# A change to a kernel

A Trainium2 kernel in Tile. Each change is traced through the code before it is run; then its result is given, and at the end why.

## The inputs

From the reference program:

~~~python
D_MODEL = 1024
BATCH = 1
SEQ = 256
DEPTH = 2
EPS = 1e-6
HEAD_DIM = 64
A_Q_HEADS = 8
A_KV_HEADS = 2
A_GROUP = A_Q_HEADS // A_KV_HEADS
WINDOW = 128
N_BUCKETS = 32
MAX_DISTANCE = 128
B_HEADS = 8
B_DK = 64
B_DV = 64
B_CONV = 4
CHUNK = 64
A_Q_W = A_Q_HEADS * HEAD_DIM
A_KV_W = A_KV_HEADS * HEAD_DIM
B_QK_W = B_HEADS * B_DK
B_V_W = B_HEADS * B_DV
B_QKV_W = 2 * B_QK_W + B_V_W
AB_SIZES = (A_Q_W, A_KV_W, A_KV_W, B_QKV_W, B_V_W, B_HEADS, B_HEADS)
AB_IN = sum(AB_SIZES)
AB_OUT = A_Q_W + B_V_W
LRU_WIDTH = D_MODEL
LRU_BLOCKS = 8
LRU_BW = LRU_WIDTH // LRU_BLOCKS
LRU_CONV = 4
LRU_C = 8.0
SC_WIDTH = D_MODEL // 2
SC_CONV = 3
CD_SIZES = (LRU_WIDTH, LRU_WIDTH, SC_WIDTH, SC_WIDTH, SC_WIDTH)
CD_IN = sum(CD_SIZES)
CD_OUT = LRU_WIDTH + SC_WIDTH
D_FF = 2816
N_EXPERTS = 8
TOP_K = 2
D_FF_EXPERT = 3584
N_EVEN = (DEPTH + 1) // 2
N_ODD = DEPTH // 2
kernel_name = 'hybrid_swa_deltanet_rglru_shortconv_moe'
~~~

The reference program's inputs, by name, type and shape:

~~~text
x: float32 [1, 256, 1024]
c: float32 [1, 1024]
rel_bias: float32 [32, 8]
ada_w: float32 [2, 1024, 6144]
ada_b: float32 [2, 6144]
norm_mix_w: float32 [2, 1024]
norm_ffn_w: float32 [2, 1024]
final_norm_w: float32 [1024]
ab_w_in: float32 [1, 1024, 2832]
attn_sinks: float32 [1, 8]
dn_conv_w: float32 [1, 4, 1536]
dn_a_log: float32 [1, 8]
dn_dt_bias: float32 [1, 8]
dn_norm_w: float32 [1, 64]
ab_w_out: float32 [1, 1024, 1024]
ffn_w_gate: float32 [1, 1024, 2816]
ffn_w_up: float32 [1, 1024, 2816]
ffn_w_down: float32 [1, 2816, 1024]
cd_w_in: float32 [1, 1024, 3584]
lru_conv_w: float32 [1, 4, 1024]
lru_conv_b: float32 [1, 1024]
lru_gate_a_w: float32 [1, 8, 128, 128]
lru_gate_a_b: float32 [1, 1024]
lru_gate_x_w: float32 [1, 8, 128, 128]
lru_gate_x_b: float32 [1, 1024]
lru_lambda: float32 [1, 1024]
sconv_w: float32 [1, 3, 512]
cd_w_out: float32 [1, 1536, 1024]
moe_router_w: float32 [1, 1024, 8]
moe_router_b: float32 [1, 8]
moe_w_gate: float32 [1, 8, 1024, 3584]
moe_w_up: float32 [1, 8, 1024, 3584]
moe_w_down: float32 [1, 8, 3584, 1024]
~~~

## The kernel

This version passes the check below. Parts that the changes do not touch are left out, as marked.

~~~python
import itertools
from contextlib import ExitStack
import numpy as np
import concourse.bass as bass
import concourse.tile as tile
from concourse import mybir
F32 = mybir.dt.float32
F32R = mybir.dt.float32r
BF16 = mybir.dt.bfloat16
I32 = mybir.dt.int32
AF = mybir.ActivationFunctionType
ALU = mybir.AluOpType
AX = mybir.AxisListType
PSUM = bass.MemoryType.PSUM
P = 128
T = 256
D = 1024
# ... lines 18 to 20 left out
NE = 8
NCH = FFE // 512
ORDER = 'qqqvqvvvkkaagaagttgttttttg'
PUMP = [8, 1, 3, 3, 4, 4, 0]
NF = 4
HALF = 64
# ... lines 27 to 35 stand in the diff
for _k, _n in COLS.items():
    COFF[_k] = (_o, _o + _n)
    _o += _n
NCOL = _o
CONSTS = dict(ident=128, stri=128, slot=128, rev8=8, ones=128,
# ... lines 41 to 47 left out
def shape_constants():
# ... lines 49 to 53 left out
    def put(name, a):
        out[:, KOFF[name][0]:KOFF[name][1]] = a
    put('ident', p == f)
    put('bones', p // 64 == f // 64)
    put('tri64', (p // 64 == f // 64) & (p <= f))
    put('stri', p < f)
    put('id64', s == c64)
    put('mneg', np.where(s <= c64, 0.0, -1e30))
    put('m8d', (s // 8 == c64 // 8) & (s < c64))
    put('mb8', (s // 16 == c64 // 16) & (s // 8 < c64 // 8))
# ... lines 64 to 70 stand in the diff
    return out
def t5_bucket(dist):
    import math
    d = np.maximum(dist, 0)
    large = 16 + (np.log(np.maximum(d, 1) / 16) / math.log(128 / 16) * 16).astype(np.int32)
    return np.where(d < 16, d, np.minimum(large, 31)).astype(np.int32)
def layout(i):
    f = {k: np.asarray(v) for k, v in i.items()}
    A = {}
    A['x'] = f['x'].reshape(2, P, D).transpose(1, 0, 2)
# ... lines 81 to 127 left out
class K:
# ... lines 129 to 136 left out
    def kc(self, name):
        a, b = KOFF[name]
        return self.konst[:, a:b] if b <= NKEEP else self.konst0[:, a - NKEEP:b - NKEEP]
    def late(self):
        nc, A = self.nc, self.A
# ... lines 142 to 152 stand in the diff
        a, b = src.shape[1:]
        for i in range(n):
            z = slice(a * b // n * i, a * b // n * (i + 1))
            self.nc.sync.dma_start(t[:, z], src.rearrange("p a b -> p (a b)")[:, z])
        return t[:, :a * b].rearrange("p (a b) -> p a b", a=a)
    def split(self, src):
        a, b = src.shape[1:]
# ... lines 160 to 163 left out
        hv = hi[:, :a * b].rearrange("p (a b) -> p a b", a=a)
        lv = lo[:, :a * b].rearrange("p (a b) -> p a b", a=a)
        self.nc.scalar.copy(hv, src)
# ... lines 167 to 172 left out
    def halves(self, src, by):
# ... lines 174 to 181 left out
        mm(ps, lh, rh, start=first, stop=False)
        mm(ps, lh, rl, start=False, stop=False)
        mm(ps, ll, rh, start=False, stop=last)
    def ada_col(self, l, j, dst, plus1):
        nc = self.nc
        for u in range(4):
            raw = self.raw(self.A['adaw'][l * 24 + j * 4 + u])
            for h in range(2):
                q = 2 * u + h
                junk = self.ap.tile([P, D], BF16, name="ajunk", bufs=1)
                nc.vector.scalar_tensor_tensor(junk, raw[:, h], 1.0, self.crow, op0=ALU.mult, op1=ALU.mult,
                                               accum_out=dst[:, q:q + 1])
# ... lines 194 to 219 left out
            ps = self.psm.tile([P, 4, P], F32, name="ms")
            for q in range(4):
                nc.tensor.transpose(ps[:, q], v[:, h * 4 + q:h * 4 + q + 1].to_broadcast([P, P]), self.kc('ident'))
            nc.scalar.copy(dst[:, h * 512:h * 512 + 512], ps.rearrange("p q c -> p (q c)"))
    def table(self, f, after):
        self.nc.scalar.activation(self.dum, after, f, bias=self.one, scale=0.0)
    def rstd(self, pool, junk=None):
        nc = self.nc
        ss = pool.tile([P, 4], F32, name="ss")
        for t in range(2):
            for h in range(2):
                hs = slice(h * 512, h * 512 + 512)
                j = pool.tile([P, 512], F32, name="junk", tag="cv", bufs=2) if junk is None else junk
                nc.scalar.activation(j, self.x[:, t, hs], AF.Square, accum_out=ss[:, 2 * t + h:2 * t + h + 1])
        r = pool.tile([P, 2], F32, name="rstd")
        nc.vector.tensor_tensor(r, ss[:, 0:4:2], ss[:, 1:4:2], op=ALU.add)
        nc.scalar.activation(r, r, AF.Sqrt, bias=self.eps, scale=1.0 / D)
        nc.vector.reciprocal(r, r)
        return r
# ... lines 239 to 256 left out
                nc.tensor.transpose(ps[:, t * P:(t + 1) * P], xs[t][:, k * P:(k + 1) * P], self.kc('ident'))
# ... lines 258 to 267 left out
            ps = self.psp.tile([P, 2, T], F32, name="pj", bufs=3)
# ... lines 269 to 276 left out
        hs = slice(h * 512, h * 512 + 512)
# ... lines 278 to 287 left out
        nc.scalar.activation(e, a, AF.Exp, scale=-1.0)
# ... lines 289 to 299 left out
    def mixer_ab(self, xT, wk, g1, Ac2, shc2):
        nc, A = self.nc, self.A
        kc = self.kc
        ident, bones = kc('ident'), kc('bones')
# ... lines 304 to 310 left out
            cv = wk.tile([P, 4, T], F32, name="cv", tag=tag, bufs=2 if tag == "cv" else 1)
# ... lines 312 to 346 left out
            ps = self.psp.tile([P, 512], F32, name="pj", bufs=3)
# ... lines 348 to 367 left out
        for _ in gk:
# ... lines 369 to 377 left out
                ps = self.psp.tile([P, 2, 256], F32, name="pj", bufs=3)
# ... lines 379 to 390 left out
        oT = []
# ... lines 392 to 408 left out
                pm = pms[kv, t] = wk.tile([P, 4, nk], F32, name="pm", tag=f"pm{t}")
                for i2 in range(0, 4, 2):
                    lg = self.psp.tile([P, 2, nk], F32, name="pj", bufs=3)
# ... lines 412 to 434 left out
                pT = wk.tile([P, 2, 4, P], F32, name="pT", bufs=1)
                for s in range(t + 1):
                    pp = self.psp.tile([P, 4, P], F32, name="pj", bufs=3)
# ... lines 438 to 440 left out
                po = self.psp.tile([P, 4, P], F32, name="pj", bufs=3)
# ... lines 442 to 533 left out
        for hh, ps in enumerate(pair(kn, kn)):
# ... lines 535 to 624 left out
        def turn(src, dsts):
            for t in range(2):
                kt = cb()
                for hp in range(4):
                    nc.tensor.transpose(kt.rearrange("p (q e) d -> p q (e d)", e=2)[:, hp],
                                        src[:, hp, t * P:(t + 1) * P], ident)
                for dst, v in dsts:
                    nc.vector.tensor_tensor(dst[:, t].rearrange("p q (e d) -> p (q e) d", e=2), kt,
                                            v[:, t * 8:t * 8 + 8, None].to_broadcast(H3), op=ALU.mult)
# ... lines 634 to 642 left out
        for hh, ps in enumerate(pair(kn, qn)):
# ... lines 644 to 686 left out
        Sd, last = None, None
# ... lines 688 to 711 left out
                S = wk.tile([P, 4, 64], F32, name="S", tag="S", bufs=4)
# ... lines 713 to 729 left out
        nc.vector.tensor_scalar(self.sp4, self.softplus_small(wk, nl, [P, 8], "sl"), 4.0, None, op0=ALU.mult)
        oThi, oTlo = oT
        for t in range(2):
# ... lines 733 to 735 left out
            ss = wk.tile([P, 8], F32, name="oss", bufs=2)
# ... lines 737 to 743 left out
            for b in range(4):
                nc.tensor.transpose(ps[:, b], of[:, b * P:(b + 1) * P], ident)
            ts_ = slice(t * P, (t + 1) * P)
            nc.scalar.copy(oThi[:, 4:8, ts_], ps)
            nc.vector.tensor_tensor(oTlo[:, 4:8, ts_], ps, oThi[:, 4:8, ts_].bitcast(F32), op=ALU.subtract)
        self.ada_row(0, 2, g1)
        self.fine = False
        accs = [self.psp.tile([P, 512], F32, name="pj", bufs=3) for _ in range(3)]
        accs.append(self.psm.tile([P, 512], F32, name="ms"))
        steps = self.out_proj('abo', 4, oT, g1, wk, accs)
        for i in range(4):
            if i == 2:
                self.fine = False
            if i == 2:
                self.ada_col(0, 4, Ac2, self.col('nf', 0, 8))
# ... lines 759 to 765 stand in the diff
            self.mm3(accs[t * 2 + h], (oT[0][:, k, ts_], oT[1][:, k, ts_]), (hv[:, 0, hs], lv[:, 0, hs]),
                     k == 0, k == nblk * 2 - 1)
        for b in range(nblk - 1):
            for kk, (hv, lv) in self.halves(self.A[name][b], 'k'):
                for t in range(2):
                    for h in range(2):
                        part(b * 2 + kk, t, h, hv, lv)
            yield
        ws = list(self.halves(self.A[name][nblk - 1], 'k'))
        for t in range(2):
            for h in range(2):
# ... lines 777 to 782 stand in the diff
        with tc.tile_pool(name="psd", bufs=1, space=PSUM, reuse_waits="tile") as psd, \
                tc.tile_pool(name="psg", bufs=3, space=PSUM, reuse_waits="tile") as psg:
            accs = [psd.tile([P, 512], F32, name=f"dn{i}") for i in range(4)]
            pend = None
            def down(hT, src, s):
                dn = self.split(src)
                for t in range(2):
                    ts_ = slice(t * P, (t + 1) * P)
                    for h in range(2):
                        hs = slice(h * 512, h * 512 + 512)
                        self.mm3(accs[t * 2 + h], (hT[0][:, ts_], hT[1][:, ts_]), (dn[0][:, 0, hs], dn[1][:, 0, hs]),
                                 s == 0, s == 21)
            for c in range(11):
                gu = [self.raw(A['fgu'][c, g]) for g in range(2)]
                rd = self.raw(A['fdn'][c])
                for s in range(2):
                    ps = psg.tile([P, 2, T], F32, name="gu")
                    cs = slice(s * P, (s + 1) * P)
                    for gi in range(2):
                        hv, lv = self.split(gu[gi][:, :, cs])
                        for k in range(8):
                            self.mm3(ps[:, gi], (hv[:, k], lv[:, k]), (xT[0][:, k], xT[1][:, k]), k == 0, k == 7)
                    hs_ = wk.tile([P, T], F32, name="hs", bufs=2)
# ... lines 806 to 809 left out
                    hl = wk.tile([P, T], F32R, name="hlo", bufs=2)
# ... lines 811 to 822 left out
    def mixer_cd(self, xT, oT, wk):
# ... lines 824 to 826 left out
        tt = wk.tile([P, 8, T], F32, name="lt", tag="lt")
        ii = wk.tile([P, 8, T], F32, name="li", tag="li")
        W2 = [P, 2, T]
        def run(b0, n, sink):
            for _ in self.proj_chan([A['cdw'][b0 + v] for v in range(n)], xT, sink):
                if b0 >= 8:
                    pump()
# ... lines 834 to 894 left out
        def put(k0, full):
            nc.scalar.copy(oh[:, k0:k0 + 2], full)
            nc.vector.tensor_tensor(ol[:, k0:k0 + 2], full, oh[:, k0:k0 + 2].bitcast(F32), op=ALU.subtract)
# ... lines 898 to 914 left out
        def yc_sink(u, ps):
# ... lines 916 to 918 left out
            put(2 * u, gy)
        for _ in between:
            pass
        run(4, 4, yc_sink)
        self.table(AF.Sqrt, oh[:, 7, 0:1].bitcast(F32))
        return oh, ol
    def route_weights(self, pool):
        nc = self.nc
        self.rw = pool.tile([P, 8, 8], F32, name="rw")
        nc.scalar.dma_start(self.rw, self.A['rw'])
        self.arw = pool.tile([P, 8, 8], F32, name="arw")
        nc.vector.tensor_tensor(self.arw, self.rw, self.A2c[:, :, None].to_broadcast([P, 8, 8]), op=ALU.mult)
        ps = self.psm.tile([P, 512], F32, name="ms")
        for k in range(8):
# ... lines 933 to 972 stand in the diff
        cand = lg
        for i in range(2):
            nc.vector.tensor_reduce(m[:, i], cand, axis=AX.X, op=ALU.max)
            sc = wk.tile(S, F32, name="score")
            nc.vector.tensor_tensor(sc, cand, m[:, i, :, None].to_broadcast(S), op=ALU.is_equal)
            nc.vector.tensor_tensor(sc, sc, rev, op=ALU.mult)
            ix = wk.tile([P, 2], F32, name="ix")
            nc.vector.tensor_reduce(ix, sc, axis=AX.X, op=ALU.max)
            nc.vector.tensor_tensor(sel[:, i], rev, ix[:, :, None].to_broadcast(S), op=ALU.is_equal)
# ... lines 982 to 989 stand in the diff
        nc.tensor.matmul(ps[:, 16:32], kc('ones'), mf, start=True, stop=True)
        nc.tensor.matmul(ps[:, 0:16], kc('stri'), mf, start=True, stop=True)
        tot = wk.tile(S, F32, name="tot")
        nc.vector.tensor_copy(tot, ps[:, 16:32].rearrange("p (t e) -> p t e", t=2))
        cnt = wk.tile([P, 8], F32, name="cnt")
        nc.vector.tensor_tensor(cnt, tot[:, 0], tot[:, 1], op=ALU.add)
        Q = [P, 8, 8]
        r8 = kc('rev8')
# ... lines 998 to 1000 left out
        nc.vector.tensor_tensor(ge, key[:, :, None].to_broadcast(Q), key[:, None, :].to_broadcast(Q), op=ALU.is_ge)
        nge = wk.tile([P, 8], F32, name="nge")
        nc.vector.tensor_reduce(nge, ge, axis=AX.X, op=ALU.add)
        perm = wk.tile(Q, F32, name="perm")
        nc.vector.tensor_tensor(perm, nge[:, None, :].to_broadcast(Q), r8[:, :, None].to_broadcast(Q), op=ALU.is_equal)
        pe = wk.tile(Q, F32, name="pe")
        nc.vector.tensor_tensor(pe, perm, r8[:, None, :].to_broadcast(Q), op=ALU.mult)
        ie = wk.tile([P, 8], F32, name="ie")
# ... lines 1009 to 1018 stand in the diff
            nc.vector.tensor_tensor(w, src[:, :, None, :].to_broadcast(R), perm[:, None].to_broadcast(R), op=ALU.mult)
# ... lines 1020 to 1029 stand in the diff
        self.table(AF.Silu, e[:, 0:1])
        w = wk.tile([P, 2], F32, name="w1")
        nc.vector.tensor_scalar(w, e, 1.0, None, op0=ALU.add)
        nc.vector.reciprocal(w, w)
        nc.vector.tensor_tensor(e, e, w, op=ALU.mult)
        gate = wk.tile(S, F32, name="gate")
        nc.vector.tensor_tensor(gate, sel[:, 0], w[:, :, None].to_broadcast(S), op=ALU.mult)
        nc.vector.tensor_tensor(sel[:, 1], sel[:, 1], e[:, :, None].to_broadcast(S), op=ALU.mult)
        nc.vector.tensor_tensor(gate, gate, sel[:, 1], op=ALU.add)
        self.gate = placed(gate, 2, "gatep")
        cntf = placed(cnt[:, None, :], 1, "cntp")[:, 0]
# ... lines 1041 to 1043 left out
        nc.vector.tensor_copy(ex[:, 0:NF], cntf[:, 0:NF])
        nc.vector.tensor_scalar(ex[:, NF:], cntf[:, NF:], float(P - HALF), None, op0=ALU.add)
        nc.vector.tensor_reduce(over[:, 8:9], ex, axis=AX.X, op=ALU.max)
        cnti = self.mp.tile([P, 9], I32, name="cnti")
        nc.vector.tensor_copy(cnti, over)
        self.cnti = cnti
        self.g2h = self.mp.tile([P, 512], F32, name="g2h")
# ... lines 1051 to 1121 stand in the diff
        nc.scalar.copy(pT, ps[:, 0:T])
        gs = wk.tile([P, 1], F32, name="gs" + half, bufs=2)
        nc.vector.tensor_copy(gs, ps[:, 256:257])
        X[e] += [pT, gs]
    def moe(self, wk, psg, psd):
# ... lines 1127 to 1136 stand in the diff
        X = {}
# ... lines 1138 to 1143 stand in the diff
            return CAP[chunks[i][0]] == HALF
        def unit(name, i, a):
            u = len(units)
            units.append((name, i, a))
# ... lines 1148 to 1151 left out
        def load(u):
            while len(pend) <= u:
                name, i, a = units[len(pend)]
                e, c = chunks[i]
                src = A[name][bass.ds(self.expert[e], 1), c, a].rearrange("e p k f -> p (e k) f")
                pend.append(self.raw(src, n=2 if len(units) - len(pend) <= 2 else 1))
# ... lines 1158 to 1167 left out
        def proj(name, i):
            e = chunks[i][0]
            for a in range(2):
                for s, j in enumerate(unit(name, i, a)):
                    def step(j=j, a=a, s=s):
                        if a + s == 0:
                            gu[name, i] = psg.tile([P, 512], F32, name="gu")
                        if half(i):
                            w, xf = part(j), X[e][0]
                            for k in range(2):
                                kk = a * 4 + s * 2 + k
# ... lines 1179 to 1182 left out
                        hv, lv = parts.pop(j)
                        xh, xl = X[e][:2]
# ... lines 1185 to 1221 left out
        def turn(i):
            h = st[i]
            ps = self.psp.tile([P, 4, P], F32, name="ms")
            for q in range(2 if half(i) else 4):
                nc.tensor.transpose(ps[:, q], h[:, q * P:(q + 1) * P], ident)
            yield
            if half(i):
                st[i] = wk.tile([P, 2, P], F32, name="hq", bufs=1)
                nc.scalar.copy(st[i], ps[:, 0:2])
                return
            hh = wk.tile([P, 4, P], F32R, name="hh", bufs=1)
            nc.scalar.copy(hh, ps)
            yield
            hl = wk.tile([P, 4, P], F32R, name="hl", bufs=1)
            nc.vector.tensor_tensor(hl, ps, hh.bitcast(F32), op=ALU.subtract)
            st[i] = (hh, hl)
        def scatter(e):
# ... lines 1239 to 1243 left out
            if CAP[e] == HALF:
# ... lines 1245 to 1252 left out
                for t in range(2):
                    for h in range(2):
                        z = slice(h * HALF, h * HALF + HALF)
                        ps = self.psp.tile([P, 512], F32, name="ms")
# ... lines 1257 to 1259 left out
                        xt = self.x[:, t, h * 512:h * 512 + 512]
# ... lines 1261 to 1265 left out
            for h in range(2):
# ... lines 1267 to 1271 left out
                nc.vector.tensor_tensor(yl, y, yh.bitcast(F32), op=ALU.subtract)
                yield
                if h == 0:
                    y = scale(acc[e][1], self.g2[:, 512:])
                    yield
                for t in range(2):
                    ps = self.psp.tile([P, 512], F32, name="ms")
                    nc.tensor.matmul(ps, pT[:, t * P:(t + 1) * P], yh, start=True, stop=False)
                    nc.tensor.matmul(ps, pT[:, t * P:(t + 1) * P], yl, start=False, stop=True)
                    yield
                    nc.vector.tensor_tensor(self.x[:, t, z], self.x[:, t, z], ps, op=ALU.add)
                    yield
        def spread(gen, ts):
# ... lines 1285 to 1291 stand in the diff
            if i:
                t = len(steps) - 1
                spread(turn(i - 1), (t, t + 1, t + 1) if i < n else (t - 2, t - 2, t - 2))
            if i < n:
# ... lines 1296 to 1300 left out
            if i:
                e, c = chunks[i - 1]
                down(i - 1)
                t = len(steps) - 1
                if c == NCH - 1 and i < n:
                    spread(scatter(e), [t + d for d in (SCATTER2 if CAP[e] == HALF else
# ... lines 1307 to 1315 stand in the diff
        for p, j in enumerate(order):
            t = use[j] - LEAD
            if p >= ring:
                t = max(t, use[order[p - ring]])
            make.setdefault(t, []).append(j)
        def refill(t):
            for j in make.get(t, ()):
                parts[j] = self.split(part(j))
        def run(t0, t1):
            for t in range(t0, t1):
                steps[t]()
# ... lines 1327 to 1373 stand in the diff
        top = nc.values_load(self.cnti[0:1, 8:9], min_val=0, max_val=T + P)
        with tc.If(top > P):
# ... lines 1376 to 1383 stand in the diff
                    nc.vector.tensor_copy(gs, ps[:, 256:257])
# ... lines 1385 to 1392 stand in the diff
                    with tc.For_i(0, NCH, 1) as c:
                        hg = []
                        for name in ('mg', 'mu'):
                            p = psg.tile([P, 512], F32, name="gu")
                            for a in range(2):
                                w = self.raw(A[name][bass.ds(self.expert[e], 1), bass.ds(c, 1), a].rearrange("e c p k f -> p (e c k) f"), self.rawp2)
                                for k in range(4):
                                    nc.tensor.matmul(p, xe[:, a * 4 + k], w[:, k], start=a + k == 0, stop=a * 4 + k == 7)
                            hg.append(p)
# ... lines 1402 to 1405 left out
                        p = self.psp.tile([P, 4, P], F32, name="ms")
                        for q in range(4):
                            nc.tensor.transpose(p[:, q], h[:, q * P:(q + 1) * P], ident)
                        hT = wk.tile([P, 4, P], F32, name="ohT", tag="yh", bufs=1)
                        nc.vector.tensor_copy(hT, p)
                        dn = [psg.tile([P, 512], F32, name="gu") for i in range(2)]
# ... lines 1412 to 1424 left out
                            p = self.psp.tile([P, 512], F32, name="ms")
                            nc.tensor.matmul(p, pT[:, t * P:(t + 1) * P], ya[:, hs], start=True, stop=True)
                            nc.vector.tensor_tensor(self.x[:, t, hs], self.x[:, t, hs], p, op=ALU.add)
    def go(self, stop=None):
        tc, nc, A = self.tc, self.nc, self.A
        es = ExitStack()
        with es:
            cp = es.enter_context(tc.tile_pool(name="cp", bufs=1))
# ... lines 1433 to 1436 left out
            self.rawp = es.enter_context(tc.tile_pool(name="rawp", bufs=5))
            self.hlp = es.enter_context(tc.tile_pool(name="hlp", bufs=4))
            self.gps = es.enter_context(ExitStack())
            self.gp = self.gps.enter_context(tc.tile_pool(name="growp", bufs=2))
# ... lines 1441 to 1457 left out
            self.eps = cp.tile([P, 1], F32, name="eps")
# ... lines 1459 to 1461 left out
    def body(self, es, cp, stop):
        tc, nc, A = self.tc, self.nc, self.A
        g1 = self.gp.tile([P, D], F32, name="grow")
        Ac = cp.tile([P, 8], F32, name="Ac", bufs=2)
        shc = cp.tile([P, 8], F32, name="shc", bufs=2)
        with tc.tile_pool(name="xtp", bufs=1, reuse_waits="tile") as self.xtp, tc.tile_pool(name="psm", bufs=1, space=PSUM) as self.psm:
            self.row(self.crow, self.cc)
            with tc.tile_pool(name="wk", bufs=1, reuse_waits="tile") as wk, \
                    tc.tile_pool(name="psp", bufs=3, space=PSUM, reuse_waits="tile") as self.psp:
                Ac2 = cp.tile([P, 8], F32, name="Ac", bufs=2)
                shc2 = cp.tile([P, 8], F32, name="shc", bufs=2)
                first = self.ada_first(Ac, shc)
# ... lines 1474 to 1484 left out
            cp2 = es.enter_context(tc.tile_pool(name="cp2", bufs=1, side="right", reuse_waits="tile"))
            self.n2, self.m2 = 4, 4
            with tc.tile_pool(name="rawpf", bufs=self.n2, side="right", reuse_waits="tile") as self.rawp2, \
                    tc.tile_pool(name="hlpf", bufs=self.m2, side="right", reuse_waits="tile") as self.hlp2, tc.tile_pool(name="wkf", bufs=1, reuse_waits="tile") as wk:
                g2 = self.gp.tile([P, D], F32, name="grow")
                g1b = self.gp.tile([P, D], F32, name="grow")
# ... lines 1491 to 1501 left out
                self.n2, self.m2 = 0, 0
# ... lines 1503 to 1506 left out
        self.n3 = 1
        self.rawp3 = es.enter_context(tc.tile_pool(name="rawp3", bufs=self.n3, side="right", reuse_waits="tile"))
        with tc.tile_pool(name="xtp", bufs=1, reuse_waits="tile") as self.xtp, tc.tile_pool(name="psm", bufs=1, space=PSUM) as self.psm, \
                tc.tile_pool(name="wk", bufs=1, reuse_waits="tile") as wk, \
                tc.tile_pool(name="psp", bufs=3, space=PSUM, reuse_waits="tile") as self.psp:
            oT = [self.xtp.tile([P, 12, T], F32R, name=n) for n in ("ohi", "olo")]
            xT = self.norm_T(wk, Ac, shc, ("lt", "li"))
# ... lines 1514 to 1520 stand in the diff
                return
        self.gps.close()
        with tc.tile_pool(name="mp", bufs=1, reuse_waits="tile") as self.mp, tc.tile_pool(name="psd0", bufs=1, space=PSUM, reuse_waits="tile") as psd0, \
                tc.tile_pool(name="psg2", bufs=3, space=PSUM, reuse_waits="tile") as psg, \
                tc.tile_pool(name="psd1", bufs=1, space=PSUM, reuse_waits="tile") as psd1, \
# ... lines 1526 to 1535 stand in the diff
    K(tc, A, out).go()
def kernel(**inputs):
    import concourse.bacc as bacc
# ... lines 1539 to 1541 left out
    for name, a in layout(inputs).items():
        arrays["in_" + name] = a
        A[name] = nc.dram_tensor("in_" + name, a.shape, mybir.dt.from_np(a.dtype), kind="ExternalInput").ap()
    out = nc.dram_tensor("out", (T, D), F32, kind="ExternalOutput").ap()
# ... lines 1546 to 1549 left out
~~~

## The check

Each version is built for the chip and then run in the instruction-level simulator with its race detector on. The run must end, and the outputs must be finite and agree with the reference within bounds. A version can fail by a data race, a semaphore race, a deadlock, NaN or inf, wrong values, a read of memory that it has not written, or a refusal by the build. The simulator fills memory that was never written with NaN and refuses most reads of bytes that still belong to an earlier tile. Tile gives a tile its slot at its first write; tiles of one tag take their slots in the order in which the code first writes them, while other ready work may be reordered; a deadlock over slots is found when the kernel is built.

## Change 1, to the kernel above

~~~diff
--- before.py
+++ after.py
@@ -27,9 +27,7 @@
 CAP = [P] * NF + [HALF] * (NE - NF)
 SCATTER = [0, 1, 2, 4, 6, 8, 10, 11, 12, 14, 16, 18, 20, 21]
 SCATTER_END = [0, 1, 2, 3, 4, 5, 6, 6, 7, 8, 9, 10, 11, 12]
-GATHER = [0, 6, 7, 8, 8, 9, 10, 11, 11, 12, 13]
 SCATTER2 = [0, 1, 2, 6, 7, 10, 11, 14, 15, 18, 19]
-GATHER2 = [0, 6, 7, 12, 13]
 LEAD = 6
 COLS = dict(c=8, ada=96, nm=16, nf=16, dnc=48, lcw=32, lcb=8, gab=8, gxb=8, lam=8, scw=12)
 COFF, _o = {}, 0
@@ -64,7 +62,7 @@
     put('mb16', (s // 32 == c64 // 32) & (s // 16 < c64 // 16))
     put('mexp', s // 8 == c64 // 8)
     put('id8', p % 8 == np.arange(8)[None, :])
-    put('slot', f + 0 * p)
+    put('slot', 1 + f + 0 * p)
     put('rev8', 8 - np.arange(8)[None, :] + 0 * p)
     put('ones', 1.0 + 0 * f + 0 * p)
     put('b8', p // 8 == f // 8)
@@ -142,11 +140,12 @@
         nc.sync.dma_start(self.konst0, A['konst'][:, NKEEP:])
         nc.sync.dma_start(self.rowp, A['rowp'].to_broadcast([P, 96]))
         nc.sync.dma_start(self.konst[:, P:], A['konst'][:, P:NKEEP])
+    def raw_tile(self):
+        self.nraw = (self.nraw + 1) % (self.n1 + self.n3 + self.n2)
+        pool = self.rawp if self.nraw < self.n1 else self.rawp3 if self.nraw < self.n1 + self.n3 else self.rawp2
+        return pool.tile([P, 2048], F32, name="raw")
     def raw(self, src, pool=None, n=1):
-        if pool is None:
-            self.nraw = (self.nraw + 1) % (self.n1 + self.n3 + self.n2)
-            pool = self.rawp if self.nraw < self.n1 else self.rawp3 if self.nraw < self.n1 + self.n3 else self.rawp2
-        t = pool.tile([P, 2048], F32, name="raw")
+        t = self.raw_tile() if pool is None else pool.tile([P, 2048], F32, name="raw")
         self.count += 1
         if self.count == 10:
             self.late()
@@ -759,7 +758,7 @@
             if i == 3:
                 self.ada_col(0, 3, shc2, None)
             next(steps)
-    def out_proj(self, name, nblk, oT, grow, wk, accs):
+    def out_proj(self, name, nblk, oT, grow, wk, accs, after=None):
         def part(k, t, h, hv, lv):
             ts_ = slice(t * P, (t + 1) * P)
             hs = slice(h * 512, h * 512 + 512)
@@ -777,6 +776,8 @@
                 for kk, (hv, lv) in ws:
                     part(nblk * 2 - 2 + kk, t, h, hv, lv)
                 self.residual(accs[t * 2 + h], t, h, grow, wk)
+                if after:
+                    after(t, h)
         yield
     def ffn(self, xT, g2, wk, fill):
         nc, A, tc = self.nc, self.A, self.tc
@@ -933,40 +934,59 @@
             nc.tensor.matmul(ps[:, 0:8], self.sh2c[:, k:k + 1].to_broadcast([P, P]), self.rw[:, k], start=k == 0, stop=k == 7)
         self.lb = pool.tile([P, 8], F32, name="lb")
         nc.vector.tensor_tensor(self.lb, ps[:, 0:8], self.rowp[:, 24:32], op=ALU.add)
-    def route(self, wk, psg, psd):
+    def logits(self, wk, pool):
+        nc = self.nc
+        hT = wk.tile([P, 2, 8, P], F32, name="hT", tag="lt")
+        pl = self.psm.tile([P, 512], F32, name="ms")
+        ss = wk.tile([P, 4], F32, name="ss")
+        todo = [(t, h) for t in range(2) for h in range(2)]
+        turned = []
+        def turn():
+            t, h = todo.pop(0)
+            xt = self.x[:, t, h * 512:h * 512 + 512]
+            ps = self.psp.tile([P, 4, P], F32, name="pj", bufs=3)
+            for kk in range(4):
+                nc.tensor.transpose(ps[:, kk], xt[:, kk * P:(kk + 1) * P], self.kc('ident'))
+            (nc.scalar.copy if todo else nc.vector.tensor_copy)(hT[:, t, 4 * h:4 * h + 4], ps)
+            j = wk.tile([P, 512], F32, name="junk", tag="cv", bufs=2)
+            nc.scalar.activation(j, xt, AF.Square, accum_out=ss[:, 2 * t + h:2 * t + h + 1])
+            turned.append((t, h))
+        def times():
+            t, h = turned.pop(0)
+            for k in range(4 * h, 4 * h + 4):
+                nc.tensor.matmul(pl[:, t * 8:t * 8 + 8], hT[:, t, k], self.arw[:, k], start=k == 0, stop=k == 7)
+        def after(t, h):
+            if t and not h:
+                turn()
+            if t and h:
+                for _ in range(3):
+                    turn()
+                    times()
+                times()
+        yield after
+        r = self.r2 = pool.tile([P, 2], F32, name="r2")
+        nc.vector.tensor_tensor(r, ss[:, 0:4:2], ss[:, 1:4:2], op=ALU.add)
+        nc.scalar.activation(r, r, AF.Sqrt, bias=self.eps, scale=1.0 / D)
+        nc.vector.reciprocal(r, r)
+        self.lg = pool.tile([P, 2, 8], F32, name="lg")
+        for t in range(2):
+            nc.vector.scalar_tensor_tensor(self.lg[:, t], pl[:, t * 8:t * 8 + 8], r[:, t:t + 1], self.lb,
+                                           op0=ALU.mult, op1=ALU.add)
+    def route(self, wk):
         nc, kc = self.nc, self.kc
         S = [P, 2, 8]
         self.fw = self.mp.tile([P, D], F32, name="fw")
         nc.scalar.dma_start(self.fw, self.A['fnw'].to_broadcast([P, D]))
-        rw, arw, lb = self.rw, self.arw, self.lb
         for name in ("h", "hh", "hl", "sg", "y", "yh", "yl"):
             wk.tile([P, 512], F32, name=name)
-        hT = [wk.tile([P, 8, P], F32, name="hT", tag="xeh", bufs=2) for _ in range(2)]
-        pl = psd[0].tile([P, 512], F32, name="dn0")
-        for t in range(2):
-            for h in range(2):
-                ps = self.psp.tile([P, 4, P], F32, name="ms")
-                for kk in range(4):
-                    nc.tensor.transpose(ps[:, kk], self.x[:, t, (4 * h + kk) * P:(4 * h + kk + 1) * P], kc('ident'))
-                hv = hT[t][:, 4 * h:4 * h + 4]
-                if t * 2 + h in (0, 1):
-                    nc.scalar.copy(hv, ps)
-                else:
-                    nc.vector.tensor_copy(hv, ps)
-                for kk in range(4):
-                    k = 4 * h + kk
-                    nc.tensor.matmul(pl[:, t * 8:t * 8 + 8], hT[t][:, k], arw[:, k],
-                                     start=k == 0, stop=k == 7)
-        r = self.rstd(self.mp, psd[1].tile([P, 512], F32, name="dn1"))
-        self.hn = self.mp.tile([P, 2, D], F32, name="hn")
+        lg, r = self.lg, self.r2
+        hn = [self.raw_tile().bitcast(F32R).rearrange("p (t d) -> p t d", t=2) for _ in range(2)]
+        self.hn = hn
         for t in range(2):
             for h in range(2):
                 hs = slice(h * 512, h * 512 + 512)
-                self.hn_last = nc.scalar.activation(self.hn[:, t, hs], self.x[:, t, hs], AF.Copy, scale=r[:, t:t + 1]).ins
+                nc.scalar.activation(hn[0][:, t, hs], self.x[:, t, hs], AF.Copy, scale=r[:, t:t + 1])
         self.table(AF.Exp, r[:, 0:1])
-        lg = wk.tile(S, F32, name="lg")
-        for t in range(2):
-            nc.vector.scalar_tensor_tensor(lg[:, t], pl[:, t * 8:t * 8 + 8], r[:, t:t + 1], lb, op0=ALU.mult, op1=ALU.add)
         rev = kc('rev8')[:, None, :].to_broadcast(S)
         m = wk.tile([P, 2, 2], F32, name="m12")
         sel = wk.tile([P, 2, 2, 8], F32, name="sel")
@@ -982,8 +1002,7 @@
             if i == 0:
                 cand = wk.tile(S, F32, name="cand")
                 nc.vector.scalar_tensor_tensor(cand, sel[:, 0], -3.0e38, lg, op0=ALU.mult, op1=ALU.add)
-        pm = wk.tile([P, 2, 2, 8], F32, name="posmask")
-        mask, pos = pm[:, 0], pm[:, 1]
+        mask = wk.tile(S, F32, name="mask")
         nc.vector.tensor_tensor(mask, sel[:, 0], sel[:, 1], op=ALU.add)
         ps = self.psp.tile([P, 512], F32, name="ms")
         mf = mask.rearrange("p t e -> p (t e)")
@@ -1009,10 +1028,13 @@
         nc.vector.tensor_reduce(ie, pe, axis=AX.X, op=ALU.add)
         iei = self.mp.tile([P, 8], I32, name="iei")
         nc.vector.tensor_scalar(iei, ie, -1.0, 8.0, op0=ALU.mult, op1=ALU.add)
-        self.expert = nc.values_load_multi_w_load_instructions(
-            iei[0:1, 0:8], engines=(mybir.EngineType.SP,), min_val=0, max_val=NE - 1)[1]
-        nc.vector.tensor_copy(pos, ps[:, 0:16].rearrange("p (t e) -> p t e", t=2))
-        nc.vector.tensor_tensor(pos[:, 1], pos[:, 1], tot[:, 0], op=ALU.add)
+        self.iei = iei
+        self.expert = {}
+        self.expert_load(NF, 1)
+        pos = wk.tile(S, F32, name="pos")
+        nc.vector.tensor_tensor(tot[:, 1], ps[:, 8:16], tot[:, 0], op=ALU.add)
+        nc.vector.scalar_tensor_tensor(pos[:, 0], ps[:, 0:8], 1.0, mask[:, 0], op0=ALU.add, op1=ALU.mult)
+        nc.vector.scalar_tensor_tensor(pos[:, 1], tot[:, 1], 1.0, mask[:, 1], op0=ALU.add, op1=ALU.mult)
         def placed(src, n, name):
             R = [P, n, 8, 8]
             w = wk.tile(R, F32, name="placew", tag=f"placew{n}")
@@ -1020,10 +1042,15 @@
             out = self.mp.tile([P, n, 8], F32, name=name)
             nc.vector.tensor_reduce(out, w, axis=AX.X, op=ALU.add)
             return out
-        pmp = placed(pm.rearrange("p a t e -> p (a t) e"), 4, "pmp")
-        self.mask, self.pos = pmp[:, 0:2], pmp[:, 2:4]
-        self.po0 = self.onehot(self.mp, NF, 0, "po0")
-        self.po0_last = self.oh_last
+        self.pos = placed(pos, 2, "posp")
+        po = self.po = self.mp.tile([P, 2, sum(CAP)], F32R, name="poall")
+        self.hsel(0, NF, HALF, NE - NF)
+        for t in range(2):
+            for h in range(2):
+                hs = slice(h * 512, h * 512 + 512)
+                nc.vector.scalar_tensor_tensor(hn[1][:, t, hs], self.x[:, t, hs], r[:, t:t + 1], hn[0][:, t, hs].bitcast(F32),
+                                               op0=ALU.mult, op1=ALU.subtract)
+        self.hsel((NE - NF) * HALF, 0, P, NF)
         e = wk.tile([P, 2], F32, name="e2")
         nc.vector.tensor_tensor(e, m[:, 1], m[:, 0], op=ALU.subtract)
         nc.scalar.activation(e, e, AF.Exp)
@@ -1051,71 +1078,85 @@
         for h in range(2):
             z = slice(h * HALF, h * HALF + HALF)
             nc.gpsimd.tensor_copy(self.g2h[z], self.g2[z, h * 512:h * 512 + 512])
-    def onehot(self, wk, e, base, name="po"):
-        nc = self.nc
-        po = wk.tile([P, 2, P], F32, name=name, bufs=2 if name == "po" else 1)
-        sl, to = self.kc('slot'), [po[:, t] for t in range(2)]
-        if CAP[e] == HALF and not base:
-            sl = sl[:, None, 0:HALF].to_broadcast([P, 2, HALF])
-            to = [x.rearrange("p (a b) -> p a b", a=2) for x in to]
-        pos = self.pos
-        if base:
-            pos = wk.tile([P, 2, 8], F32, name="posb")
-            nc.vector.tensor_scalar(pos, self.pos, -float(base), None, op0=ALU.add)
+    def expert_load(self, e, n):
+        v = self.nc.values_load_multi_w_load_instructions(
+            self.iei[0:1, e:e + n], engines=(mybir.EngineType.SP,), min_val=0, max_val=NE - 1)[1]
+        for i in range(n):
+            self.expert[e + i] = v[i]
+    def hsel(self, c, e, m, n):
+        R = [P, n, m]
         for t in range(2):
-            self.oh_last = nc.vector.tensor_scalar(to[t], sl, pos[:, t, e:e + 1], self.mask[:, t, e:e + 1],
-                                                   op0=ALU.is_equal, op1=ALU.mult).ins
-        return po
-    def slots(self, po, e):
+            self.nc.vector.tensor_tensor(self.po[:, t, c:c + n * m].rearrange("p (e s) -> p e s", e=n),
+                                         self.kc('slot')[:, None, 0:m].to_broadcast(R),
+                                         self.pos[:, t, e:e + n, None].to_broadcast(R), op=ALU.is_equal)
+    def po_of(self, e, t):
+        c = (e - NF) * HALF if CAP[e] == HALF else (NE - NF) * HALF + e * P
+        return self.po[:, t, c:c + CAP[e]].bitcast(F32)
+    def slots(self, po, e, m):
         nc = self.nc
         ps = self.psp.tile([P, 512], F32, name="ms")
+        for z in range(0, P, m):
+            o = ps[z:z + m]
+            for t in range(2):
+                if m == P:
+                    nc.tensor.transpose(o[:, t * P:(t + 1) * P], po(t), self.kc('ident'))
+                else:
+                    nc.tensor.matmul(o[:, t * P:(t + 1) * P], po(t), self.kc('ident'), start=True, stop=True)
+            for t in range(2):
+                nc.tensor.matmul(o[:, 256:257], po(t), self.gate[:, t, e:e + 1], start=t == 0, stop=t == 1)
+        return ps
+    def gather(self, po, p, k):
         for t in range(2):
-            nc.tensor.transpose(ps[:, t * P:(t + 1) * P], po[:, t], self.kc('ident'))
-        for t in range(2):
-            nc.tensor.matmul(ps[:, 256:257], po[:, t], self.gate[:, t, e:e + 1], start=t == 0, stop=t == 1)
-        return ps
-    def gather(self, po, ps, k0):
-        for k, p in enumerate(ps, k0):
-            for t in range(2):
-                self.nc.tensor.matmul(p, self.hn[:, t, k * P:(k + 1) * P], po[:, t, 0:p.shape[1]], start=t == 0, stop=t == 1)
+            for v in self.hn:
+                self.nc.tensor.matmul(p, v[:, t, k * P:(k + 1) * P], po(t), start=t == 0 and v is self.hn[0],
+                                      stop=t == 1 and v is self.hn[1])
     def modulate(self, eng, out, ps, k):
         a, b = self.A2c[:, k:k + 1], self.sh2c[:, k:k + 1]
         if eng is self.nc.scalar:
             eng.activation(out, ps, AF.Identity, scale=a, bias=b)
         else:
             eng.tensor_scalar(out, ps, a, b, op0=ALU.mult, op1=ALU.add)
-    def expert_in(self, wk, e, X, first=False):
+    def gather_half(self, X):
         nc = self.nc
-        po = self.po0 if first else self.onehot(wk, e, 0)
-        if CAP[e] == HALF:
-            xf = wk.tile([P, 8, HALF], F32, name="xeq", bufs=2)
-            X[e] = [xf]
+        m = (NE - NF) * HALF
+        xq = self.mp.tile([P, 8, m], F32, name="xq")
+        for k in range(0, 8, 2):
+            ps = self.psp.tile([P, 2, m], F32, name="ms")
+            for i in range(2):
+                self.gather(lambda t: self.po[:, t, 0:m], ps[:, i], k + i)
+                self.modulate((nc.scalar, nc.vector)[i], xq[:, k + i], ps[:, i], k + i)
+        for e in range(NF, NE):
+            X[e] = [xq[:, :, (e - NF) * HALF:(e - NF + 1) * HALF]]
+    def gather_full(self, wk, X, a, xf):
+        nc = self.nc
+        c = (NE - NF) * HALF + a * P
+        if xf is None:
+            for e in (a, a + 1):
+                X[e] = [wk.tile([P, 8, P], F32R, name=n, bufs=2) for n in ("xeh", "xel")]
+        for k in range(8):
+            ps = self.psp.tile([P, 2, P], F32, name="ms")
+            self.gather(lambda t: self.po[:, t, c:c + 2 * P], ps.rearrange("p a s -> p (a s)"), k)
+            if xf is not None:
+                self.modulate((nc.scalar, nc.vector)[k % 2], xf[:, k].rearrange("p a s -> p (a s)"), ps.rearrange("p a s -> p (a s)"), k)
+            else:
+                f = wk.tile([P, 2, P], F32, name="xf", tag="y")
+                for i in range(2):
+                    self.modulate(nc.scalar, X[a + i][0][:, k], ps[:, i], k)
+                self.modulate(nc.vector, f, ps, k)
+                for i in range(2):
+                    nc.vector.tensor_tensor(X[a + i][1][:, k], f[:, i], X[a + i][0][:, k].bitcast(F32), op=ALU.subtract)
             yield
-            ps = self.psp.tile([P, 8, HALF], F32, name="ms")
-            self.gather(po, [ps[:, k] for k in range(8)], 0)
+    def expert_split(self, wk, X, e, xf):
+        X[e] = [wk.tile([P, 8, P], F32R, name=n, bufs=2) for n in ("xeh", "xel")]
+        for k4 in range(2):
+            ks = slice(k4 * 4, k4 * 4 + 4)
+            self.nc.scalar.copy(X[e][0][:, ks], xf[:, ks])
             yield
-            for k in range(8):
-                self.modulate(nc.vector if first and k % 2 else nc.scalar, xf[:, k], ps[:, k], k)
+            self.nc.vector.tensor_tensor(X[e][1][:, ks], xf[:, ks], X[e][0][:, ks].bitcast(F32), op=ALU.subtract)
             yield
-        else:
-            xh = wk.tile([P, 8, P], F32R, name="xeh", bufs=2)
-            xl = wk.tile([P, 8, P], F32R, name="xel", bufs=2)
-            X[e] = [xh, xl]
-            yield
-            for k4 in range(2):
-                ks = slice(k4 * 4, k4 * 4 + 4)
-                ps = self.psp.tile([P, 4, P], F32, name="ms")
-                self.gather(po, [ps[:, k] for k in range(4)], k4 * 4)
-                yield
-                f = wk.tile([P, 4, P], F32, name="xf", tag="y")
-                for k in range(4):
-                    self.modulate(nc.scalar, f[:, k], ps[:, k], k4 * 4 + k)
-                yield
-                nc.scalar.copy(xh[:, ks], f)
-                yield
-                nc.vector.tensor_tensor(xl[:, ks], f, xh[:, ks].bitcast(F32), op=ALU.subtract)
-                yield
-        ps = self.slots(po, e)
+    def expert_slots(self, wk, X, e):
+        nc = self.nc
+        ps = self.slots(lambda t: self.po_of(e, t), e, CAP[e])
         yield
         half = "h" if CAP[e] == HALF else ""
         pT = wk.tile([P, T], F32R, name="poT" + half, bufs=2)
@@ -1127,10 +1168,10 @@
         nc, A = self.nc, self.A
         fs = [(e, c) for e in range(NF) for c in range(NCH)]
         hs = [(e, c) for e in range(NF, NE) for c in range(NCH)]
-        chunks = [hs[0], *fs[0:2]]
-        for a, b in zip(fs[2:], hs[1:]):
-            chunks += [a, b]
-        chunks.append(hs[-1])
+        chunks = [hs[0], *fs[0:4]]
+        for a, b in zip(fs[4:], hs[1:]):
+            chunks += [b, a]
+        chunks += hs[-3:]
         n = len(chunks)
         assert n == NE * NCH
         ident = self.kc('ident')
@@ -1138,6 +1179,7 @@
         units, parts, pend = [], {}, []
         steps, due = [], {}
         use, order = {}, []
+        xf23 = self.mp.tile([P, 8, 2, P], F32, name="xf23")
         gu, st, acc = {}, {}, {}
         ring = self.m1 + self.m2
         def half(i):
@@ -1285,7 +1327,6 @@
             for t in ts:
                 at(t, lambda: next(gen, None))
             at(ts[-1], lambda: [None for _ in gen])
-        gens = {e: self.expert_in(wk, e, X, first=e == NF) for e in range(NE)}
         for i in range(n + 1):
             if i < n:
                 proj('mg', i)
@@ -1307,9 +1348,11 @@
                                                         SCATTER_END if e == NF - 1 else SCATTER)])
             if i < n:
                 e, c = chunks[i]
-                if c == 3 and e + 1 not in (NF, NE):
+                if c == 3:
                     t = len(steps) - 1
-                    spread(gens[e + 1], [t + d for d in (GATHER2 if CAP[e] == HALF else GATHER)])
+                    spread(self.expert_slots(wk, X, e), [t, t + 1])
+                    if e + 1 in (2, 3):
+                        spread(self.expert_split(wk, X, e + 1, xf23[:, :, e - 1]), [t + 2, t + 4, t + 6, t + 8])
         last = len(steps) - 1
         assert max(due) <= last
         make = {}
@@ -1327,47 +1370,49 @@
                 for f in due.get(t, ()):
                     f()
                 refill(t)
+        load(3)
+        self.expert_load(0, NF)
+        self.expert_load(NF + 1, NE - NF - 1)
+        load(5)
         with self.tc.manual_schedule():
-            for _ in gens[NF]:
-                pass
-            spread(gens[0], [0, 1, 1, 2, 2, 3, 3, 4, 4, 5, 6])
-            with self.tc.issue_after(self.hn_last), self.tc.issue_after(self.po0_last):
-                for t in range(min(make), 0):
-                    refill(t)
-            run(0, last - 3)
-            load(len(units) - 1)
+            self.gather_half(X)
         self.overflow(wk, psg)
+        spread(self.gather_full(wk, X, 0, None), range(8))
+        spread(self.gather_full(wk, X, 2, xf23), range(8, 16))
         with self.tc.manual_schedule():
-            run(last - 3, last + 1)
-        self.last_scatter(wk, psg, acc[NE - 1], *X[NE - 1][-2:])
-    def last_scatter(self, wk, psg, acc, pT, gs):
+            for t in range(min(make), 0):
+                refill(t)
+            run(0, last + 1)
+        self.last_scatter(wk, psg, psd, acc[NE - 1], *X[NE - 1][-2:])
+    def last_scatter(self, wk, psg, psd, acc, pT, gs):
         nc = self.nc
         ss = wk.tile([P, 4], F32, name="ss")
         r = wk.tile([P, 2], F32, name="rstd")
         junk = wk.tile([P, 512], F32, name="junk", tag="sg")
         halves = [slice(h * 512, h * 512 + 512) for h in range(2)]
         y = wk.tile([P, 512], F32, name="yz", tag="y")
+        pss = [psd[h].tile([P, 512], F32, name=f"dn{h}") for h in range(2)]
+        pss += [psg.tile([P, 512], F32, name="gu") for h in range(2)]
+        for t in range(2):
+            for h in range(2):
+                nc.tensor.matmul(pss[2 * t + h], self.kc('ident'), self.x[:, t, halves[h]], start=True, stop=False)
         nc.vector.scalar_tensor_tensor(y, acc, gs, self.g2h, op0=ALU.mult, op1=ALU.mult)
         self.table(AF.Sqrt, y[:, 0:1])
+        for t in range(2):
+            for h in range(2):
+                z = slice(h * HALF, h * HALF + HALF)
+                nc.tensor.matmul(pss[2 * t + h], pT[z, t * P:(t + 1) * P].bitcast(F32), y[z], start=False, stop=True)
         for t in range(2):
             o = wk.tile([P, D], F32, name="ofin", tag="xeh", bufs=2)
             rt = r[:, t:t + 1]
             for h in range(2):
-                hs = halves[h]
-                ps = psg.tile([P, 512], F32, name="gu")
-                z = slice(h * HALF, h * HALF + HALF)
-                nc.tensor.matmul(ps, pT[z, t * P:(t + 1) * P].bitcast(F32), y[z], start=True, stop=True)
-                xt = self.x[:, t, hs]
-                nc.vector.tensor_tensor(xt, xt, ps, op=ALU.add)
-                nc.scalar.activation(junk, xt, AF.Square, accum_out=ss[:, 2 * t + h:2 * t + h + 1])
-                nc.gpsimd.tensor_tensor(o[:, hs], xt, self.fw[:, hs], op=ALU.mult)
+                nc.scalar.activation(junk, pss[2 * t + h], AF.Square, accum_out=ss[:, 2 * t + h:2 * t + h + 1])
             nc.vector.tensor_tensor(rt, ss[:, 2 * t:2 * t + 1], ss[:, 2 * t + 1:2 * t + 2], op=ALU.add)
             nc.scalar.activation(rt, rt, AF.Sqrt, bias=self.eps, scale=1.0 / D)
             nc.vector.reciprocal(rt, rt)
-            nc.vector.tensor_scalar(o[:, 0:512], o[:, 0:512], rt, None, op0=ALU.mult)
-            nc.scalar.activation(o[:, 512:], o[:, 512:], AF.Copy, scale=rt)
-            for hs in halves:
-                nc.sync.dma_start(self.out[t * P:(t + 1) * P, hs], o[:, hs])
+            for h, hs in enumerate(halves):
+                nc.vector.scalar_tensor_tensor(o[:, hs], pss[2 * t + h], rt, self.fw[:, hs], op0=ALU.mult, op1=ALU.mult)
+                (nc.scalar if t and h else nc.sync).dma_start(self.out[t * P:(t + 1) * P, hs], o[:, hs])
     def overflow(self, wk, psg):
         nc, A, tc = self.nc, self.A, self.tc
         ident = self.kc('ident')
@@ -1376,8 +1421,12 @@
             for e in range(NE):
                 cnt = nc.values_load(self.cnti[0:1, e:e + 1], min_val=0, max_val=T)
                 with tc.If(cnt > CAP[e]):
-                    po = self.onehot(wk, e, CAP[e])
-                    ps = self.slots(po, e)
+                    pos = wk.tile([P, 2], F32, name="posb")
+                    nc.vector.tensor_scalar(pos, self.pos[:, :, e], -float(CAP[e]), None, op0=ALU.add)
+                    pv = wk.tile([P, 2, P], F32R, name="opo", tag="hl", bufs=1)
+                    for t in range(2):
+                        nc.vector.tensor_tensor(pv[:, t], self.kc('slot'), pos[:, t:t + 1].to_broadcast([P, P]), op=ALU.is_equal)
+                    ps = self.slots(lambda t: pv[:, t].bitcast(F32), e, P)
                     pT = wk.tile([P, T], F32, name="opT", tag="yl", bufs=1)
                     nc.scalar.copy(pT, ps[:, 0:T])
                     gs = wk.tile([P, 1], F32, name="ogs")
@@ -1385,8 +1434,8 @@
                     xe = wk.tile([P, 8, P], F32, name="oxe", tag="xeh", bufs=2)
                     for k4 in range(2):
                         ps = self.psp.tile([P, 4, P], F32, name="ms")
-                        self.gather(po, [ps[:, k] for k in range(4)], k4 * 4)
                         for k in range(4):
+                            self.gather(lambda t: pv[:, t], ps[:, k], k4 * 4 + k)
                             self.modulate(nc.vector, xe[:, k4 * 4 + k], ps[:, k], k4 * 4 + k)
                     ya = wk.tile([P, D], F32, name="oya", tag="xel", bufs=2)
                     nc.vector.memset(ya, 0.0)
@@ -1514,7 +1563,10 @@
             self.mixer_cd(xT, oT, wk)
             self.route_weights(cp2)
             accs = [self.psp.tile([P, 512], F32, name="cb", bufs=4) for _ in range(4)]
-            for _ in self.out_proj('cdo', 6, oT, g1b, self.xtp, accs):
+            logits = self.logits(wk, cp2)
+            for _ in self.out_proj('cdo', 6, oT, g1b, self.xtp, accs, next(logits)):
+                pass
+            for _ in logits:
                 pass
             self.dump('x3', self.x)
             if stop == 'cd':
@@ -1526,10 +1578,10 @@
                 tc.tile_pool(name="psdh", bufs=1, space=PSUM, reuse_waits="tile") as psdh, \
                 tc.tile_pool(name="psp2", bufs=2, space=PSUM, reuse_waits="tile") as self.psp:
             psd = (psd0, psd1, psdh)
-            self.n2 = 8
+            self.n2 = 7
             with tc.tile_pool(name="wkm", bufs=1, reuse_waits="tile") as wk:
                 with tc.tile_pool(name="rawp2", bufs=self.n2, reuse_waits="tile") as self.rawp2:
-                    self.route(wk, psg, psd)
+                    self.route(wk)
                     self.moe(wk, psg, psd)
                     self.dump('x4', self.x)
 def build(tc, A, out):
~~~

### Trace

1. The hunks, in order.
- `GATHER` and `GATHER2` are removed.
- `slot` becomes 1..128.
- `raw_tile()` is factored out with the same ring.
- `out_proj` gains the callback `after(t, h)`.
- New `logits`: `hT` on tag "lt", `pl` in `psm` "ms", transposes into "pj", and `ss`, `r2`, `lg`.
- `route`: `hn` becomes two raw-ring tiles bitcast to F32R (hi from ScalarE, lo from VectorE).
- `mask` is separate, `pos` becomes (pos+1)·mask, and experts load in parts.
- `poall` is [P,2,768] F32R, written by `hsel`.
- `slots`, `gather`, `gather_half`, `gather_full`, `expert_split` and `expert_slots` are new or rewritten.
- The chunk order changes and `xf23` is added.
- `overflow` moves ahead of the main run.
- `last_scatter` accumulates x and y in four banks: dn0, dn1 and two "gu".
- `overflow` builds `pv` on tag "hl".
- `body` drives `logits`, and `n2` goes from 8 to 7.

2. `logits`. Does a `turn()` read x before its residual?
- `after(1,0)` turns (0,0), which is already added.
- `after(1,1)` turns (0,1), (1,0), (1,1), with `times` for (0,0), (0,1), (1,0), then (1,1).
- `start=k == 0` for t=1 comes after the t=0 group's `k == 7`. The Trainium skill (PSUM — Partial Sum Buffer) states that a first matmul clears the bank's bits and leaves the data. Columns 0:8 therefore survive for the `lg` read.
- `pl` holds the single `psm` slot until `lg`. Lines 276 to 287 (`residual`) are partly left out, and no `psm` use is printed there.
- "lt" was sized [P,8,T] = 8192 B, and `hT` is 2·8·128·4 = 8192 B. Whether `oh`/`ol` sit on "lt" depends on lines 824 to 826, which are left out.
- All four `ss` columns are written before `r` reads them.

3. Positions. `ps[:, 0:16]` holds the exclusive prefix per tile.
- `tot[:, 1]` is overwritten with prefix + `tot[:, 0]` only after `cnt` has read it, and Tile orders that pair.
- A selected token gets 1..cnt and an unselected one gets 0. `slot` starts at 1, so 0 never matches.
- In `overflow`, pos − CAP = 1..128 matches `slot`, and unselected tokens go negative. The numbering is consistent.

4. `poall` layout.
- `hsel(0, 4, 64, 4)` writes columns 0:256.
- `hsel(256, 0, 128, 4)` writes columns 256:768.
- `po_of(5)` is 64:128 and `po_of(3)` is 640:768.
- `gather_full` reads 256:512 for a=0 and 512:768 for a=2. Every read column has a writer.

5. `gather`. In `gather_half` and `gather_full` each k is four F32R matmuls with N=256, start on the first and stop on the last.
- In `gather_half`, `ps[:, 0]` finishes and is read by ScalarE before `ps[:, 1]` starts. Tile serializes engines on one tile's bank.
- The one-hot values are exact, so hi+lo reproduces x·r.
- The F32R operands are written as F32R by compute engines, through `bitcast(F32R)` views of the `hn` tiles. The Trainium skill does not say whether a builder check looks at the underlying F32 tile.

6. `slots` with m=64. z takes 0 and 64, and `po(t)` is [128,64] as the stationary operand, giving 64 output partitions at a start of 0 or 64. Columns 0:256 and 256 are written on all 128 partitions. The gate group starts after the two identity matmuls, so `pT` and `gs` read written data.

7. Chunk order. `hs[0]`, `fs[0:4]`, then 24 pairs from `hs[1:25]` and `fs[4:28]`, then `hs[25:28]`: 5 + 48 + 3 = 56.
- `xf23[:, :, e - 1]` gives index 0 for expert 2 and index 1 for expert 3, matching a=2.
- "xeh" has 2 slots, holding X0 and X1 from steps 0 to 7.
- The split for X2 is issued at expert 1, c=3 (`fs[10]`). Expert 0's last projection was `fs[6]`, so the slot is free.
- X3 at `fs[17]` follows expert 1's end at `fs[13]`.
- `expert_slots` runs at c=3 and appends `pT` and `gs` before the scatter at c=6.
- Step 0 uses only `xq`. `fs[0]` starts after the four mg and four mu steps of chunk 0, near step 8, when k=0..7 have been written. Lines 1296 to 1300 are left out.

8. Raw ring slots. The ring is n1 + n3 + n2 = 5 + 1 + 7 = 13, with n1 inferred from `rawp` bufs=5.
- The two `hn` tiles take two consecutive positions, and `load(5)` takes six more before `overflow`.
- The new lifetimes raise a question about `overflow`, which draws `self.raw(..., self.rawp2)` inside `tc.If`. The two `hn` tiles and six weight tiles are live across the If, since their readers come later.
- `rawp2` has 7 slots and 8 consecutive ring positions are live. A start at position 5 would cover 5 to 12 and fill `rawp2` entirely. A start at 6 would cover 6 to 12 and 0, and also fill it. The If could then never get a slot.
- Any other start leaves at least one slot free. The value of `nraw` depends on counts in left-out lines. In the earlier section n2 = 0 with n3 = 1, so the ring was modulo 6 and `nraw` lies in 0..5 on entry.
- The first `hn` tile lands at 1..6. Starts 5 and 6 (`nraw` 4 or 5) fill the pool. Starts 1 to 4 use 3 to 6 slots.
- If `mixer_cd` and 'cdo' leave `nraw` at 4 or 5, the build finds a slot deadlock. With one free slot the overflow loop can proceed, since each `w` is consumed by its four matmuls. The printed lines do not fix the start.

9. `hn` release. `hn` is read until step 15, and its ring positions return at units 11 and 12. The place where `load` is called during the run is in lines 1158 to 1167, which are left out. A DMA for unit 11 waits on SP at most for step 15, whose gather needs `po` and `hn` and stands behind steps that use units up to 7. Units 0 to 10 feed steps up to about 22, at two steps a unit. Splits run `LEAD = 6` steps ahead, so unit 11 is first needed near step 16. This is tight but acyclic.

10. Expert values. `load(3)` covers units 0 to 3, chunk 0's mg and mu, which need `expert[4]`. That value was loaded in `route`. Units 4 and 5 come after both `expert_load` calls, so no key is missing.

11. `overflow` tags. "hl", "yl", "yh", "xeh" and "xel" are free before the run, because X0 and X1 are first written in step 0. `self.gate`, `pos`, `cnti` and `g2` are all written in `route` or earlier. The additions to x commute with later scatters. `gather_full` reads `hn` and `r`-free data, so an overflow update of x does not leak into the expert inputs.

12. `last_scatter`.
- The last expert is half-size. The old `psdh` pool suggests its `acc` lives there, which leaves dn0 and dn1 free after expert 3's scatter.
- Each `pss` bank gets an fp32 identity matmul of x (start), then the y matmul (accumulate).
- The K=64 tiles at rows 0 and 64 go to different banks. Each shares its bank with the earlier full-array matmul, which is a different tiling mode. The Trainium skill (TensorE: Matmul & The Clock Gate) states that matmuls start and end in program order, and the y matmul also waits on VectorE's `y`.
- The final `scalar_tensor_tensor` has one PSUM tensor input, which is legal.

13. SBUF.
- Removed, of the larger tiles: `hn` 8192, `po0` 1024, one raw slot 8192, `po` 2048, `xeq` 4096 and `placew4` 1024 B, a total of 24576 B.
- Added: `poall` 6144, `xq` 8192 and `xf23` 8192 B, a total of 22528 B.
- For these tiles the net change is a decrease of 2048 B.

14. Weighing. No fault follows with certainty from the printed lines. The open risks, in order, are the `rawp2` slot exhaustion inside the If (step 8), a builder objection to F32R views of F32 tiles, and a tag clash on "lt". The riskiest new access is `gather` reading `hn` from the raw ring. It is closed by the two writer loops in `route`, which precede every `gather` call. The forecast is a pass.

Verdict before the run: it passes the check (chance of passing: 62 in 100).

### Result

The version deadlocked.

~~~text
DeadlockException: Deadlock detected!
Tile raw_6356 (needed by I-6268, BassTileConditionalBlock from kernel.py::1420) is waiting for a slot of tag 'raw' (without tag= or offset=, a tile's tag is its name) of pool 'rawp2' (bufs=7); only 6 of that tag's slots are held (by raw_6129, raw_6131, raw_6133, raw_6135, raw_6202, raw_6204), but this control-flow block can't start until as many are free as its body uses.
If the tiles on a line above must be live at the same time, raise bufs= for their tag or give some of them another tag.
  line 1598, in kernel: with tile.TileContext(nc) as tc:
~~~

## Trying a fix

Step 8 named the pool, but let the If run with one free slot. The message refuses that: `rawp2` has 7 slots, 6 are held, and the block needs as many free as its body uses. The evenly numbered raw_6129 to raw_6135 fit units 0 to 3 of `load(3)`; raw_6202 and raw_6204, after the `expert_load` calls, fit `load(5)`. With n1 = 5 and n3 = 1, `hn` at 4 and 5 puts these units at 6 to 11. Their readers follow the If, so moving `overflow` ahead of `run` set off the fault. `rawp2` must be empty there. Beside `hn`, rawp still has four slots: exactly `load(3)`. Units 4 and 5 must load after the If.

~~~diff
--- before.py
+++ after.py
@@ -1371,11 +1371,13 @@
                     f()
                 refill(t)
+        self.nraw = -1
         load(3)
         self.expert_load(0, NF)
         self.expert_load(NF + 1, NE - NF - 1)
-        load(5)
         with self.tc.manual_schedule():
             self.gather_half(X)
         self.overflow(wk, psg)
+        self.nraw = self.n1 + self.n3 - 1
+        load(5)
         spread(self.gather_full(wk, X, 0, None), range(8))
         spread(self.gather_full(wk, X, 2, xf23), range(8, 16))
~~~

Units 0 to 3 take ring positions 0 to 3 in `rawp`, so no `rawp2` slot is held at the If. Units 4 to 10 then fill `rawp2`, and `hn` is reached again only at units 15 and 16. No SBUF is added. Unit 11 now waits for unit 0, which ends sooner than `hn`. The remaining risks are the calls of `load` in left-out lines and a second fault behind this deadlock, such as a tag or race fault. A pass is likelier than not. Chance of passing: 69 in 100.

The patched version passed the check.

The run confirms that the patch cures the slot deadlock for the check; it was not run on a chip. It gives up loading units 4 and 5 ahead of the If. "`rawp2` must be empty there" is unproven: only one free slot is shown too few, and the two parts of the patch, the new start of the ring and the later `load(5)`, were not tested apart. "n1 = 5" rests on left-out lines. The patch also counts on `hn` leaving four slots of `rawp` free; that `hn` stands at 4 and 5 is inferred from the tiles that the message lists, since the value of `nraw` on entry to `route` rests on left-out lines. Setting `self.nraw` before `route` would also fix where `hn` lands.

## Why change 1 failed

The deciding rule comes from the message: the control-flow block starts only when as many slots of a tag are free as its body uses. Weight tiles read after the If keep theirs until it has run, so the wait is a cycle. Before the change, `overflow` came after `run(0, last - 3)`, when few weight tiles were still unread, and `n2` was 8.

On a chip. The build stops while the instructions are being ordered, so no program exists and nothing reaches a chip.

The trace in hindsight. Step 8 found the place and the live tiles, then closed on an unchecked claim: "With one free slot the overflow loop can proceed, since each `w` is consumed by its four matmuls." It treated the `tc.If` body as straight-line code that recycles one slot, and so confined the deadlock to starts 5 and 6. The likely start, 4, was one that it counted as safe.

The step's own range left 4 to 0 slots free. The printed loop body allocates four `rawp2` tiles a trip ('mg' and 'mu', `a` in 0 and 1) before the down projection. The message does not print how many slots the body is counted as using, only that one free slot is too few. Four draws a trip for each of the eight experts, against 4 to 0 free slots, put every start in doubt, and step 14 should have forecast a deadlock.

The other two risks of step 14, the F32R views of `hn` and `hT` on tag "lt", are untouched by the repair, and the patched version passed.

To carry over. When a `tc.If` or another control-flow block stands between prefetched tiles and their readers, count the slots of each tag still held at the block's entry. Compare the free ones with what the tiles first written in the body use of that tag, at most all of its slots, because, as the message puts it, the block can't start until as many are free as its body uses, however soon its body would give each slot back.
